# A change to a kernel

A Trainium2 kernel in raw Bass. Each change is traced through the code before it is run; then its result is given, and at the end why.

## The inputs

From the reference program:

~~~python
D_MODEL = 1024
BATCH = 1
SEQ = 256
DEPTH = 2
HEAD_DIM = 64
ROPE_THETA = 500000.0
ROT_DIM = HEAD_DIM // 4
GRID_W = 64
EPS = 1e-6
NEG_INF = -1e30
QBLK = 128
A_HEADS = 3 * D_MODEL // (4 * HEAD_DIM)
A_WIDTH = A_HEADS * HEAD_DIM
A_PATTERNS = ((128, 1), (512, 4), (2048, 16))
B_GROUP_DIM = 64
B_GROUPS = D_MODEL // (4 * B_GROUP_DIM)
B_WIDTH = B_GROUPS * B_GROUP_DIM
B_CHUNK = 128
EVEN_IN = 3 * A_WIDTH + 2 * B_WIDTH
C_HEADS = D_MODEL // (2 * HEAD_DIM)
C_Q_RANK = D_MODEL // 4
C_KV_RANK = D_MODEL // 8
C_NOPE = HEAD_DIM
C_ROPE = HEAD_DIM // 2
C_V = HEAD_DIM
D_HEADS = D_MODEL // (2 * HEAD_DIM)
D_KV_HEADS = 2
D_GROUP = D_HEADS // D_KV_HEADS
D_THETA = 10000.0
ODD_IN = C_Q_RANK + C_KV_RANK + C_ROPE + (D_HEADS + 2 * D_KV_HEADS) * HEAD_DIM
N_EXPERTS = 16
EC_FACTOR = 2
EXPERT_FF = 512
N_Q_HEADS = 8
N_KV_HEADS = 2
GROUP = N_Q_HEADS // N_KV_HEADS
WINDOW = 128
ATTN_BLOCK = WINDOW
Q_WIDTH = N_Q_HEADS * HEAD_DIM
KV_WIDTH = N_KV_HEADS * HEAD_DIM
def setup_inputs(seed=0):
    out = dict(first_inputs(seed))
    for name, value in second_inputs(seed + 1).items():
        if name != "x":
            out[name + "_2"] = value
    return out
def setup_inputs(seed=0):
    import zlib
    import numpy as np
    out = dict(_drawn_inputs(seed))
    spreads = {}
    factors = {'even_gmlp_norm': 2.966,
     'even_b_spatial': 2.881,
     'odd_cq_norm': 8.0,
     'odd_ckv_norm': 8.0,
     'odd_dq_norm': 8.0,
     'odd_dk_norm': 8.0,
     'norm_ffn1_2': 4.677,
     'norm_mix_2': 3.495,
     'norm_ffn2_2': 5.541,
     'attn_sinks_2': 18.126,
     'conv_ln_g_2': 22.343,
     'conv_ln_b_2': 23.126,
     'gate_a_b_2': 51.319,
     'gate_x_b_2': 33.801,
     'norm_final_2': 22.141,
     'conv_b_b_2': 8.0,
     'lru_conv_b_2': 4.944,
     'rel_bias_2': 3.226}
    for name, (base, spread) in spreads.items():
        noise = np.random.default_rng([zlib.crc32(name.encode()), seed]).standard_normal(out[name].shape)
        drawn = base * np.exp(spread * noise) if base else spread * noise
        out[name] = jnp.asarray(drawn.astype(out[name].dtype))
    for name, factor in factors.items():
        out[name] = (out[name] * factor).astype(out[name].dtype)
    return out
~~~

## The kernel

This version passes the check below. Parts that the changes do not touch are left out, as marked.

~~~python
from contextlib import ExitStack
import concourse.bass as bass
import numpy as np
from concourse import mybir
F32 = mybir.dt.float32
F32R = mybir.dt.float32r
ACT = mybir.ActivationFunctionType
ALU = mybir.AluOpType
AX = mybir.AxisListType
P = 128
T = 256
NT = T // P
D = 1024
KD = D // P
SLOT = 4096
# ... lines 16 to 21 left out
FT = FF // P
UNITS = 3 * FT
UNIT = SLOT // 4
NEAR = 64
SPLIT = 4
HD = 64
A_HEADS, C_HEADS, G_HEADS, S_HEADS = 12, 8, 8, 8
# ... lines 29 to 47 left out
    at, out = 0, {}
# ... lines 49 to 55 left out
def build(nc, stream, ahead, params, consts, buckets, final_rows, x_in, out):
    ctx = ExitStack()
    with ctx:
# ... lines 59 to 75 left out
        stat = sb("stat", [P, 256])
        kept_base = nc.sbuf_base
        kept_slot = sb("kept_slot", [P, SLOT])
        bank = [ctx.enter_context(nc.psum_tensor(f"bank{i}", [P, 512], F32)) for i in range(8)]
# ... lines 80 to 87 left out
        def region(at, shape):
            n = int(np.prod(shape))
            ap = W[:, at:at + n]
            if len(shape) == 2:
                return ap.rearrange("p (a b) -> p a b", a=shape[0])
            if len(shape) == 3:
                return ap.rearrange("p (a b c) -> p a b c", a=shape[0], b=shape[1])
            return ap
        def part(name, base, at, shape, past=0):
            return nc.alloc_sbuf_tensor_at(name, [P] + shape, F32R, offset=base + 4 * at + past)
        hT_hi = part("hT_hi", hT_base, 0, [KD, T])
        norm_lo, cat_lo = part("norm_lo", cat_base, 0, [KD, T]), part("cat_lo", xn_base, 0, [KD, T])
        near_both = nc.alloc_sbuf_tensor_at("near_both", [P, 2, KD, T], F32R, offset=hT_base - NEAR)
        near_lo, near_hi = near_both[:, 0, :, :], near_both[:, 1, :, :]
        act_hi, act_lo = (part(name, work_base, at, [2, T], NEAR) for name, at in (("act_hi", 3072), ("act_lo", 3584)))
        unit_hi, unit_lo = part("unit_hi", work_base, 5632, [SPLIT, UNIT]), part("unit_lo", work_base, 9728, [SPLIT, UNIT])
        rec_units = [[part(f"rec_unit{b}_{i}", base, at + i * UNIT, [UNIT]) for i in range(2)]
# ... lines 105 to 111 stand in the diff
        x_loaded = [sem("x0_loaded"), sem("x1_loaded")]
        first_in = [sem(f"first{u}_in") for u in range(3)]
# ... lines 114 to 130 left out
        turn_src = sem("turn_src")
# ... lines 132 to 139 left out
        squared = sem("squared")
        heads_out = sem("heads_out")
# ... lines 142 to 167 left out
        unit_used = sem("unit_used")
# ... lines 169 to 257 left out
        A_GROUPS = pair_groups([(lambda t, b=b: uA[:, t, A_QK + b * P:A_QK + (b + 1) * P], P, qkA[b]) for b in range(12)])
        uC = region(0, (NT, 1280))
# ... lines 260 to 266 stand in the diff
        row_scale = xnf[:, 0:T]
        cT = xnf[:, 0:768].rearrange("p (k t) -> p k t", k=3)
# ... lines 269 to 273 left out
        C1_GROUPS = [
            ([(uC[:, t, k * P:(k + 1) * P], k * T + t * P, P, P) for k in range(2) for t in range(NT)],
             [(cT[:, k, :], (P, k * T, T), cg[:, k:k + 1]) for k in range(2)]),
            ([(uC[:, t, 256:384], t * P, P, P) for t in range(NT)], [(cT[:, 2, :], (P, 0, T), cg[:, 2:3])]),
# ... lines 278 to 335 left out
        TURNS, TURN_AT = [], {}
# ... lines 337 to 344 left out
        TURN_DONE, totals = [], {}
        for name, (first, end) in TURN_AT.items():
# ... lines 347 to 350 left out
        def turn_pe(pe, name, lo=0, hi=None):
            first, end = TURN_AT[name]
            for g in range(first + lo, end if hi is None else first + hi):
                if g >= 4:
                    pe.wait_ge(*TURN_DONE[g - 4])
                for src, at, rows, cols in TURNS[g][0]:
                    out = bank[g % 4][0:rows, at:at + cols]
                    if name == "s1" and g == end - 1:
                        last = nc.tensor.matmul(out, src, flip, start=True, stop=True)
                    else:
                        last = nc.tensor.transpose(out, src, ident)
                last.then_inc(turned, 1)
        def turn_evac(eng, which, name, lo=0, hi=None):
            first, end = TURN_AT[name]
            for g in range(first + lo, end if hi is None else first + hi):
                if g % 2 != which:
                    continue
                eng.wait_ge(turned, g + 1)
                for dst, (rows, at, n), gain in TURNS[g][1]:
                    src = bank[g % 4][0:rows, at:at + n]
                    if which == 0:
                        last = nc.scalar.activation(dst, src, ACT.Copy, scale=1.0 if gain is None else gain)
                    elif gain is None:
                        last = nc.vector.tensor_copy(dst, src)
                    else:
                        last = nc.vector.tensor_scalar(dst, src, gain, None, ALU.mult)
                last.then_inc(turn_out[which], 1)
# ... lines 378 to 384 left out
        def split_evac(eng, which, name, j):
            g = TURN_AT[name][0] + j - CAT_FROM.get(name, 0)
            if which == 0:
                eng.wait_ge(turned, g + 1)
            else:
                eng.wait_ge(turn_hi, TURN_DONE[g][1])
            left_lo = cat_lo if name.startswith("cat") else norm_lo
            for kk in range(2):
                k = 2 * j + kk
                src = split_bank(name, g)[:, kk * T:(kk + 1) * T]
                if name in NEAR_TURNS:
                    high, low = near(near_hi, k), near(near_lo, k)
                else:
                    high, low = hT_hi[:, k, :], left_lo[:, k, :]
                gain = None if name.startswith("cat") else gains[:, int(name[1:]), k:k + 1]
                if which == 0:
                    last = nc.scalar.activation(high, src, ACT.Copy, scale=1.0 if gain is None else gain)
                elif gain is None:
                    last = nc.vector.tensor_tensor(low, src, high.bitcast(F32), ALU.subtract)
                else:
                    last = nc.vector.scalar_tensor_tensor(low, src, gain, high.bitcast(F32), ALU.mult,
                                                          ALU.subtract)
            last.then_inc(turn_lo if which else turn_hi, 1)
        def turns_out(eng, name):
            first, end = TURN_AT[name]
            for g in range(max(first, end - 2), end):
                eng.wait_ge(*TURN_DONE[g])
# ... lines 412 to 414 left out
            return max(3 * f, 1)
        def down_unit(f):
# ... lines 417 to 423 stand in the diff
        def low_count(name, u):
            return sum(1 for i in range(u + 1) if not slot_end(name, i))
        FOLLOWS_UNITS = ("ffn1", "ffn2")
        UNIT_BASE, LOW_BASE = {}, {}
        for name in STAGE_UNITS:
            UNIT_BASE[name] = sum(STAGE_UNITS[i] for i in UNIT_BASE)
            LOW_BASE[name] = sum(low_count(i, STAGE_UNITS[i] - 1) for i in LOW_BASE)
        def raw_unit(name, u):
# ... lines 432 to 439 stand in the diff
            return unit_hi[:, buffer(name, u), :]
        def low_buf(name, u):
            if name in ("r_in", "r_out"):
                return rec_units[(u + (16 if name == "r_out" else 0)) % 3][1][:, :]
            return unit_lo[:, buffer(name, u), :]
        def split_high(act, name, u, it=0):
            n = START[name] + u // 4
            if name == "a_in" and u < 3:
                act.wait_ge(first_in[u], 16)
            elif u % 4 == 0 or (name == "a_in" and u == 3):
                act.wait_ge(slot_in[n % RING], 16 * (n // RING + 1) + 16 * it)
            if u >= depth(name) or name in FOLLOWS_UNITS or name == "r_out":
                act.wait_ge(unit_used, UNIT_BASE[name] + u - depth(name) + 1 + PASS_UNITS * it)
            nc.scalar.activation(high_buf(name, u), raw_unit(name, u), ACT.Copy).then_inc(hi_done, 1)
        def split_low(v, name, u, it=0):
            n = START[name] + u // 4
            v.wait_ge(hi_done, UNIT_BASE[name] + u + 1 + PASS_UNITS * it)
            low = nc.vector.tensor_tensor(low_buf(name, u), raw_unit(name, u), high_buf(name, u).bitcast(F32),
                                          ALU.subtract)
            low.then_inc(slot_used[n % RING] if slot_end(name, u) else lo_done, 1)
        def high_ready(pe, name, u, it=0):
            pe.wait_ge(hi_done, UNIT_BASE[name] + u + 1 + PASS_UNITS * it)
        def low_ready(pe, name, u, it=0):
            n = START[name] + u // 4
            if slot_end(name, u):
                pe.wait_ge(slot_used[n % RING], n // RING + 1 + it)
            else:
                pe.wait_ge(lo_done, LOW_BASE[name] + low_count(name, u) + (PASS_UNITS - RING) * it)
# ... lines 468 to 470 left out
        def left_ready(pe, name, j):
# ... lines 472 to 476 left out
            else:
                pe.wait_ge(*TURN_DONE[TURN_AT[turns][0] + j - TURNED_FROM.get(turns, 0)])
        def plain(n, width, last=True):
# ... lines 480 to 508 left out
        def proj_bank(m, t):
            return bank[(4 if split_stage(m) else 0) + 2 * t + m % 2]
        def freed(m, t):
            return sum(1 for i in range(m + 1) if i not in UNCOUNTED and not (i in LAST_ADDS and (t == 1 or split_stage(i)[0] in TAILS)))
        def proj_pe(pe, name):
            for m in range(*PROJ_AT[name]):
                n, tiles, rhs, lhs, width, last_use = PROJ[m]
                loaded(pe, n)
                for t in range(NT):
                    if m >= 2 and m not in (PROJ_AT["c_up"][0], PROJ_AT["c_up"][0] + 1):
                        ge(pe, proj_free[t], freed(m - 2, t))
                    for k in range(tiles):
                        mm = nc.tensor.matmul(proj_bank(m, t)[:, 0:width], lhs(k, t), rhs(k),
                                              start=(k == 0), stop=(k == tiles - 1))
                    if t == 1 and last_use:
# ... lines 524 to 531 stand in the diff
                width = PROJ[m][4]
                for t in range(NT):
                    if m >= 2:
                        ge(pe, proj_free[t], freed(m - 2, t))
                if m in LAST_ADDS and name in TAILS and name != "r_out":
                    for t in range(NT):
                        for j in range(4):
                            u = 4 * (m - first) + j
                            high = high_buf(name, u).rearrange("p (k c) -> p k c", k=2)
                            low = low_buf(name, u).rearrange("p (k c) -> p k c", k=2)
                            high_ready(pe, name, u)
                            low_ready(pe, name, u)
                            for kk in range(2):
                                for left, right in ((left_hi, high), (left_lo, high), (left_hi, low)):
                                    mm = nc.tensor.matmul(proj_bank(m, t)[:, 0:width],
# ... lines 547 to 549 left out
                                                          skip_group_check=True)
                            if t == 1:
                                mm.then_inc(unit_used, 1)
# ... lines 553 to 557 left out
                for j in range(4):
                    u = 4 * (m - first) + j
                    high = high_buf(name, u).rearrange("p (k c) -> p k c", k=2)
                    low = low_buf(name, u).rearrange("p (k c) -> p k c", k=2)
# ... lines 562 to 564 left out
                    if name == "r_out" and u == 7:
                        low_ready(pe, name, u)
                        for t in range(NT):
# ... lines 568 to 572 left out
                            mm.then_inc(unit_used if t else tail_done, 1)
# ... lines 574 to 581 left out
                    for kk in range(2):
                        for t in range(NT):
                            mm = nc.tensor.matmul(proj_bank(m, t)[:, 0:width], left_hi[:, 2 * j + kk, t * P:(t + 1) * P],
                                                  low[:, kk, 0:width], start=False, stop=(j == 3 and kk == 1),
                                                  skip_group_check=True)
                    mm.then_inc(unit_used, 1)
                    if after is not None:
                        after(m - first, j)
        def split_proj(eng, which, name, dst=None, midway=None, after=None, among=None, evac=None, factor=None):
            first, end = PROJ_AT[name]
            part_of = split_low if which else split_high
            for j in range(4):
                if j == 2 and midway is not None:
                    midway()
                if j >= TURNED_FROM.get(SPLIT_PROJ[name], 0):
                    if evac is not None:
                        evac(eng, j)
                    elif name not in ("a_out", "s_out"):
                        split_evac(eng, which, SPLIT_PROJ[name], j)
                if j >= EARLY or name not in STAGE_AFTER.values():
                    part_of(eng, name, j)
            if factor is not None:
# ... lines 604 to 610 stand in the diff
                if dst is not None and dst(m - first) is not None:
                    proj_copy_one(eng, m, which, dst(m - first))
                if after is not None:
                    after(m - first)
# ... lines 615 to 621 stand in the diff
                eng.wait_ge(proj_done[t], sum(1 for i in range(m + 1)
                                              if not (t == 1 and PROJ[i][5]) and split_stage(i) is None))
        ROW_SCALED = {"a_in": "n0", "c_in": "n2"}
        def proj_copy_one(eng, m, t, dst, scalar=None):
            proj_out(eng, m, t)
            src = proj_bank(m, t)[:, 0:PROJ[m][4]]
# ... lines 628 to 630 left out
            row = ROW_SCALED.get(name)
# ... lines 632 to 648 left out
        def residual_add(v, name, rows_done=None):
# ... lines 650 to 786 left out
        def route_rows_pe(pe, p, q, t):
            pe.wait_ge(*(X_SOURCE[p] if t else PARTS[p][2]))
            for j in (2, 3):
                g = TURN_AT[f"n{q}"][0] + j
                pe.wait_ge(*TURN_DONE[g - 2 if t else g - 4])
# ... lines 792 to 940 left out
        def restore_pool(pool):
            pool.wait_ge(power_out, POWERS["f0"] + 1)
            pool.wait_ge(turned, TURN_AT["n4"][1])
# ... lines 944 to 950 left out
        def norm_pe(pe, q):
# ... lines 952 to 955 left out
            for g in range(first, end):
                if g >= 4:
                    pe.wait_ge(*TURN_DONE[g - 4])
# ... lines 959 to 1004 left out
        def turn_probs_pe(pe, name, i):
            g = PAIR_AT[name] + i
            pe.wait_ge(norm_done, g + 1)
            for hh in range(2):
                ge(pe, probsT_done, 2 * g - 1 + hh)
                for s in range(NT):
                    for t in range(NT):
                        mm = nc.tensor.transpose(bank[hh][:, s * T + t * P:s * T + (t + 1) * P],
                                                 PROBS[name][:, g % 3, hh, t * T + s * P:t * T + (s + 1) * P], ident)
                mm.then_inc(probs_turned, 1)
        def weigh_pe(pe, name, i):
            g, heads = PAIR_AT[name] + i, HEADS[name][2 * i:2 * i + 2]
            ge(pe, cat_low, g - 1)
            for s in range(NT):
                for hh in range(2):
                    if s == 0:
                        pe.wait_ge(probsT_done, 2 * g + hh + 1)
                    at = hh * NT * T + s * T
                    mm = nc.tensor.matmul(bank[2 + g % 2][64 * hh:64 * hh + 64, 0:T], heads[hh][2](s),
# ... lines 1024 to 1036 stand in the diff
                if i == 1 and name == "a":
                    pe.wait_ge(*TURN_DONE[TURN_AT["cat_a"][0]])
                if i >= 1:
                    weigh_pe(pe, name, i - 1)
            if before_last is not None:
                before_last()
            weigh_pe(pe, name, n - 1)
# ... lines 1044 to 1062 left out
                nc.scalar.activation(PROBS_T[name][:, g % 2, hh * 512:(hh + 1) * 512], bank[hh][:, :],
                                     ACT.Copy).then_inc(probsT_done, 1)
        def heads_hi_act(act, name, i):
# ... lines 1066 to 1075 stand in the diff
                    probsT_act(act, name, i - 1)
                if i >= 2:
                    heads_hi_act(act, name, i - 2)
            probsT_act(act, name, n - 1)
            heads_hi_act(act, name, n - 2)
            heads_hi_act(act, name, n - 1)
# ... lines 1082 to 1105 left out
        def norm_probs_dve(v, name, i):
# ... lines 1107 to 1112 left out
            for hh in range(2):
                for t in range(NT):
                    row, c = PROBS[name][:, g % 3, hh, t * T:(t + 1) * T], 2 * hh + t
                    last = nc.vector.tensor_scalar(row, row, rsum[:, c:c + 1], None, ALU.mult)
            last.then_inc(norm_done, 1)
        def heads_lo_dve(v, name, i):
            g = PAIR_AT[name] + i
# ... lines 1120 to 1126 stand in the diff
            if first is not None:
# ... lines 1128 to 1135 stand in the diff
                    heads_lo_dve(v, name, i - 2)
                if between is not None:
                    between(i)
            if last is not None:
                last(v)
            heads_lo_dve(v, name, n - 2)
            heads_lo_dve(v, name, n - 1)
        def rope(v, items, half, signal=None, at=TMP, scratch=W):
# ... lines 1144 to 1169 left out
        def a_mix_dve(v):
# ... lines 1171 to 1194 left out
            def gate_product():
                v.wait_ge(gating_done, 1)
                for g in range(4):
                    mixed = bank[0][:, g * P:(g + 1) * P].rearrange("p (t c) -> p t c", t=NT)
                    gu = gate_u[:, :, g * HD:(g + 1) * HD]
                    last = nc.vector.scalar_tensor_tensor(gu, mixed, pc("bs")[:, g:g + 1], gu, ALU.add, ALU.mult)
                last.then_inc(turn_src, 1)
            def after(c):
                if c == 1:
                    gate_norm()
                elif c == 2:
                    gate_scale()
                elif c == 3:
                    rotate()
                    gate_product()
# ... lines 1210 to 1216 stand in the diff
            nc.vector.memset(band[:, 2 * P:3 * P], 0.0)
            step(v, nc.vector.tensor_tensor(band[:, P:2 * P], band[:, P:2 * P], ident, ALU.subtract))
            step(v, nc.vector.tensor_scalar(band[:, P:2 * P], band[:, P:2 * P], TIE, -TIE, ALU.mult, ALU.add))
            split_proj(v, 1, "a_out")
            residual_add(v, "a_out", lambda: turn_evac(v, 1, "n1", 0, 2))
        def a_mix_act(act):
            def after(c):
# ... lines 1224 to 1227 left out
                elif c == 4:
# ... lines 1229 to 1232 left out
        def a_mix_pe(pe):
            def after(c, j):
# ... lines 1235 to 1244 left out
                elif c == 4:
                    pe.wait_ge(turn_src, 2)
                    turn_pe(pe, "a")
            split_proj_pe(pe, "a_in", after)
            projected(pe, "a_in")
            turns_out(pe, "a")
            def gated_turn():
                turn_pe(pe, "cat_a")
            attend_pe(pe, "a", gated_turn)
            split_proj_pe(pe, "a_out", rows_done=lambda: route_turn_pe(pe, 1, 1))
# ... lines 1255 to 1260 stand in the diff
            def latents():
                v.wait_ge(proj_free[0], freed(C_IN, 0))
                v.wait_ge(proj_free[1], freed(C_IN, 1))
                for t in range(NT):
                    for i, cols in enumerate((slice(0, 256), slice(256, 384))):
                        last = nc.vector.tensor_tensor_reduce(xnf[:, 768 + 384 * t + cols.start:768 + 384 * t + cols.stop], uC[:, t, cols],
                                                              uC[:, t, cols], 1.0, 0.0, ALU.mult, ALU.add,
                                                              stat[:, 80 + 2 * i + t:81 + 2 * i + t])
                step(v, last)
                nc.vector.tensor_scalar(stat[:, 80:82], stat[:, 80:82], 1.0 / 256, EPS, ALU.mult, ALU.add)
                nc.vector.tensor_scalar(stat[:, 82:84], stat[:, 82:84], 1.0 / 128, EPS, ALU.mult,
                                        ALU.add).then_inc(power_in, 1)
                for t in range(NT):
                    rope(v, [(uC[:, t, 384:416].unsqueeze(1), ropeC[:, 0, t, :], ropeC[:, 1, t, :])], 16, at=1536 + 64 * t, scratch=xnf)
                for t in range(NT):
                    nc.vector.tensor_copy(kc[:, t, :, HD:C_DIM],
                                          uC[:, t, 384:416].unsqueeze(1).to_broadcast([P, C_HEADS, C_DIM - HD]))
                v.wait_ge(power_out, POWERS["latents"] + 1)
                for t in range(NT):
                    nc.vector.tensor_scalar(uC[:, t, 0:256], uC[:, t, 0:256], stat[:, 104 + t:105 + t], None, ALU.mult)
                    last = nc.vector.tensor_scalar(uC[:, t, 256:384], uC[:, t, 256:384], stat[:, 106 + t:107 + t], None,
                                                   ALU.mult)
# ... lines 1283 to 1290 stand in the diff
            def head_rope(t, lo, hi):
                rope(v, [(uC[:, t, lo:hi].rearrange("p (h c) -> p h c", c=HD), ropeD[:, 0, t, :], ropeD[:, 1, t, :])],
                     16, at=768, scratch=xnf)
            def queries():
                for t in range(NT):
                    gained(t, 1)
                v.wait_ge(squared, 2)
                step(v, nc.vector.tensor_reduce(stat[:, 84:100], sq_q.rearrange("p t (h c) -> p (t h) c", c=HD), AX.X,
                                                ALU.add))
                nc.vector.tensor_scalar(stat[:, 84:100], stat[:, 84:100], 1.0 / HD, EPS, ALU.mult,
                                        ALU.add).then_inc(power_in, 1)
                v.wait_ge(heads_out, NT)
                head_rope(0, 512, 1024)
                v.wait_ge(proj_free[0], freed(C_IN + 3 + 1, 0))
                v.wait_ge(proj_free[1], freed(C_IN + 3 + 1, 1))
# ... lines 1306 to 1325 stand in the diff
                v.wait_ge(power_out, POWERS["heads_k"] + 1)
                for t in range(NT):
                    for b in range(4):
                        at = 1024 + (b // 2) * HD
                        last = nc.vector.tensor_scalar(dkk[:, t, b, :], uC[:, t, at:at + HD],
# ... lines 1331 to 1339 stand in the diff
                    split_evac(eng, 1, "n2", j)
# ... lines 1341 to 1354 stand in the diff
                    if c == 2:
                        last = nc.scalar.activation(uC[:, t, 1152:1280], src[:, P:2 * P], ACT.Copy, scale=rs)
                    last.then_inc(squared, 1)
            def after(c):
                if c == 1:
                    squares(1)
                    for m in range(*PROJ_AT["c_up"]):
                        if m == PROJ_AT["c_up"][1] - 1:
# ... lines 1363 to 1379 stand in the diff
                if c == 1 and j == 2:
                    pe.wait_ge(turn_src, 3)
                    turn_pe(pe, "c1")
# ... lines 1383 to 1399 stand in the diff
        def moe_slots(n0, e, first):
            back = sum(1 for at in HELD if not first or at < (e, 0))
# ... lines 1402 to 1409 left out
        route_bank = [[bank[4 + 2 * t + PROJ_AT[name][0] % 2] for t in range(NT)] for name in ("a_out", "c_out")]
        rank_bank = [[bank[5 + 2 * t - PROJ_AT[name][0] % 2] for t in range(NT)] for name in ("a_out", "c_out")]
# ... lines 1412 to 1417 left out
        def moe_pe(pe, l, n0):
# ... lines 1419 to 1425 left out
            for k in range(4):
                if k % 2 == 0:
                    pe.wait_ge(*TURN_DONE[turns + k // 2])
# ... lines 1429 to 1431 left out
            for t in range(NT):
                for k in range(4, KD):
                    if t:
                        pe.wait_ge(*TURN_DONE[turns + k // 2])
# ... lines 1436 to 1463 left out
            def group(g, first, final=False):
                seen = 4 * l + g
                later = 0 if first else 32 * (g - 1)
                for e in range(GRP):
# ... lines 1468 to 1480 left out
                    for half, n in enumerate((na, nb)):
# ... lines 1482 to 1484 left out
                        for kk in range(4):
                            for j in range(4):
                                mm = nc.tensor.matmul(bank[4 + e % 2][32 * j:32 * j + 32, 0:256],
# ... lines 1488 to 1490 left out
                                                      skip_group_check=True)
# ... lines 1492 to 1512 left out
                    for j in range(4):
# ... lines 1514 to 1517 left out
                        for i in range(4):
                            mm = nc.tensor.matmul(bank[7][32 * i:32 * i + 32, 0:256],
                                                  actT_e[:, e % 2, j * CAP:(j + 1) * CAP],
                                                  w[:, j, i * 256:(i + 1) * 256], start=(j == 0), stop=(j == 3),
                                                  skip_group_check=True)
# ... lines 1523 to 1536 left out
                for i in range(4):
                    half, t = divmod(i, 2)
                    mm = nc.tensor.matmul(bank[2 * t + half][:, :], pcur[:, t * P:(t + 1) * P],
                                          ybuf[:, half * 512:(half + 1) * 512], start=first, stop=True,
                                          skip_group_check=True)
# ... lines 1542 to 1709 left out
        def ffn_pe(pe, i):
# ... lines 1711 to 1714 left out
            def hidden(f, u, which, it):
                out = hidden_bank(f, which)[:, 0:T]
                high, low = parts(u)
# ... lines 1718 to 1724 left out
                mm.then_inc(unit_used, 1)
            def first_hidden():
                units = [(hidden_bank(0, which)[:, 0:T], *parts(u)) for which, u in enumerate((gate_unit(0), up_unit(0)))]
                def by_high(j):
                    pe.wait_ge(turn_hi, TURN_DONE[first + j][1])
# ... lines 1730 to 1733 left out
                def by_low(j):
                    pe.wait_ge(*TURN_DONE[first + j])
                    for k in (2 * j, 2 * j + 1):
                        for out, high, low in units:
                            mm = nc.tensor.matmul(out, high[:, k, :], near(near_lo, k), start=False, stop=(k == KD - 1))
                            if k == KD - 1:
                                mm.then_inc(unit_used, 1)
# ... lines 1741 to 1771 left out
            def down(f, it=0):
                u = down_unit(f)
                high, low = high_buf(name, u), low_buf(name, u)
                high_ready(pe, name, u, it)
                pe.wait_ge(ffn_act, base + f + 1 + PASS * it)
                if f == FT - 1:
                    low_ready(pe, name, u, it)
                    for i, (t, cols) in enumerate(FFN_ORDER[name]):
# ... lines 1780 to 1785 left out
                        mm.then_inc(unit_used if i == 3 else tail_done, 1)
# ... lines 1787 to 1801 left out
                mm.then_inc(unit_used, 1)
# ... lines 1803 to 1840 left out
        def ffn_dve(v, i):
            base, name = FT * i, f"ffn{i}"
            def scaled(f, which, it=0):
                u, out = (up_unit(f), up_f) if which else (gate_unit(f), silu_f)
                v.wait_ge(unit_used, UNIT_BASE[name] + u + 1 + PASS_UNITS * it)
                nc.vector.tensor_tensor(out[:, f % 2, :], hidden_bank(f, which)[:, 0:T], row_scale,
                                        ALU.mult).then_inc(ffn_scaled, 1)
            def product(f, it=0):
                if f >= 2:
                    v.wait_ge(unit_used, UNIT_BASE[name] + down_unit(f - 2) + 1 + PASS_UNITS * it)
# ... lines 1851 to 1884 left out
            for i, (t, cols) in enumerate(FFN_ORDER[name]):
                if i == 3:
                    v.wait_ge(unit_used, UNIT_BASE[name] + UNITS)
# ... lines 1888 to 1897 left out
        def s_mix_pe(pe):
            n0 = START["s_in"]
            places = [(n0, 0, P), (n0, 2 * P, 3 * P), (n0 + 1, 0, P), (n0 + 1, 2 * P, 3 * P)]
            for c, (n, av, ag) in enumerate(places):
# ... lines 1902 to 1904 left out
                for at, col in ((0, av), (T, ag)):
                    for k in range(KD):
                        if c == 0 and at == 0 and k % 2 == 0:
                            pe.wait_ge(*TURN_DONE[TURN_AT["n5"][0] + k // 2])
# ... lines 1909 to 1921 left out
            pe.wait_ge(wide_dve, 4)
            projected(pe, "s_in")
# ... lines 1924 to 1930 stand in the diff
            attend_pe(pe, "s")
            pe.wait_ge(conv_done, 1)
# ... lines 1933 to 1936 left out
            first, end = PROJ_AT["s_out"]
            for u, (c, j) in enumerate(MIXED_UNITS):
                high = high_buf("s_out", u).rearrange("p (k c) -> p k c", k=2)
                low = low_buf("s_out", u).rearrange("p (k c) -> p k c", k=2)
# ... lines 1941 to 1949 left out
                if (c, j) == MIXED_UNITS[-1]:
                    low_ready(pe, "s_out", u)
                    for t in range(NT):
                        for kk in range(2):
                            for left, right in ((hT_hi, high), (cat_lo, high), (hT_hi, low)):
                                mm = nc.tensor.matmul(proj_bank(first + c, t)[:, :], left[:, 2 * j + kk, t * P:(t + 1) * P],
                                                      right[:, kk, :], start=False, stop=(kk == 1 and right is low),
                                                      skip_group_check=True)
                        mm.then_inc(unit_used if t else tail_done, 1)
# ... lines 1959 to 1962 left out
                for kk in range(2):
                    for t in range(NT):
                        for left in (hT_hi, cat_lo):
                            nc.tensor.matmul(proj_bank(first + c, t)[:, :], left[:, 2 * j + kk, t * P:(t + 1) * P],
                                             high[:, kk, :], start=(j == 0 and kk == 0 and left is hT_hi), stop=False,
                                             skip_group_check=True)
# ... lines 1969 to 1973 left out
                mm.then_inc(unit_used, 1)
# ... lines 1975 to 2020 left out
        def s_mix_dve(v):
# ... lines 2022 to 2062 left out
            last.then_inc(turn_src, 1)
            turn_evac(v, 1, "s1")
            v.wait_ge(rows_in, 32)
            between = [107, 114, 120, 126, 128]
# ... lines 2067 to 2092 left out
        def conv_low(v, j):
            g = TURN_AT["cat_s"][0] + j - 2
            v.wait_ge(turn_hi, TURN_DONE[g][1])
            nc.vector.tensor_tensor(cat_lo[:, 2 * j:2 * j + 2, :], silu_s[:, 2 * j - 4:2 * j - 2, :],
                                    hT_hi[:, 2 * j:2 * j + 2, :].bitcast(F32), ALU.subtract).then_inc(turn_lo, 1)
# ... lines 2098 to 2100 left out
        def r_mix_pe(pe):
            turns = TURN_AT["n8"][0]
            def halves(g):
                for i in range(2):
                    u, out = 2 * g + i, bank[(g + 4) % 8][:, i * T:(i + 1) * T]
                    high = high_buf("r_in", u).rearrange("p (k c) -> p k c", k=KD)
                    low = low_buf("r_in", u).rearrange("p (k c) -> p k c", k=KD)
                    high_ready(pe, "r_in", u)
                    for k in range(KD):
                        if u == 0 and k % 2 == 0:
                            pe.wait_ge(*TURN_DONE[turns + k // 2])
# ... lines 2112 to 2116 left out
                    mm.then_inc(unit_used, 1)
# ... lines 2118 to 2142 left out
        def r_mix_act(act):
# ... lines 2144 to 2152 left out
            for g in range(4):
                act.wait_ge(unit_used, UNIT_BASE["r_in"] + 2 * g + 2)
# ... lines 2155 to 2159 left out
        def r_gelu_act(act, g):
            act.wait_ge(unit_used, UNIT_BASE["r_in"] + 2 * g + 10)
# ... lines 2162 to 2507 left out
def weight_stream(i):
    s = np.zeros((N_SLOTS, P, SLOT), np.float32)
    ahead = np.zeros((2 * AHEAD, P, SLOT), np.float32)
    def put(n, pieces):
        w, at = s[n].reshape(P, KD, 512), 0
        for m in pieces:
            w[:, :, at:at + m.shape[1]] = m.reshape(KD, P, -1).transpose(1, 0, 2)
            at += m.shape[1]
# ... lines 2516 to 2518 left out
    def experts(name, l):
        for e in range(E):
# ... lines 2521 to 2530 left out
            three[2].reshape(P, 4, D)[:] = i["moe_w_down"][l, e].reshape(4, P, D).transpose(1, 0, 2)
    def ffn(name, g, u, d):
        cut = lambda m, f: m[:, f * P:(f + 1) * P].reshape(KD, P, P).transpose(1, 0, 2).reshape(P, UNIT)
# ... lines 2534 to 2537 left out
        for n, m in enumerate(units):
            s[START[name] + n // 4][:, (n % 4) * UNIT:(n % 4 + 1) * UNIT] = m
    wide("a_in", np.roll(i["even_w_in"][0], 512, 1))
    wide("a_out", i["even_w_out"][0])
    experts("moe0", 0)
# ... lines 2543 to 2549 stand in the diff
    wide("c_out", i["odd_w_out"][0])
    experts("moe1", 1)
    ffn("ffn0", i["ffn1_wg_2"][0], i["ffn1_wu_2"][0], i["ffn1_wd_2"][0])
    w, n = i["even_w_in_2"][0], START["s_in"]
    a, g = (lambda c: w[:, 768 + c * P:896 + c * P]), (lambda c: w[:, 1280 + c * P:1408 + c * P])
    put(n, [a(0), g(0), a(1), g(1)])
    put(n + 1, [a(2), g(2), a(3), g(3)])
    put(n + 2, [w[:, 0:512]])
    put(n + 3, [w[:, 512:768]])
    w = i["even_w_out_2"][0].reshape(4, 2, P, 2, 512).transpose(3, 0, 2, 1, 4)
# ... lines 2560 to 2590 left out
~~~

## The check

Each version is built for the chip and then run in the instruction-level simulator with its race detector on. The run must end, and the outputs must be finite and agree with the reference within bounds. A version can fail by a data race, a semaphore race, a deadlock, NaN or inf, wrong values, a read of memory that it has not written, or a refusal by the build. The simulator fills memory that was never written with NaN and refuses most reads of bytes that still belong to an earlier tile. The race detector takes semaphore waits and drains, with what follows from them, as order. Queue order serves between TensorE's matmuls and transposes, except in the row-tile case below; on another engine it does not order a compute instruction's write after an earlier compute instruction's read, whatever the distance. It also counts as data races, when nothing orders them, two engines on one PSUM bank and 32-partition quadrant, reads included; two matmuls from different row tiles of one tiling mode into one bank and quadrant; and two Pool instructions in which different Q7 cores both read or both write the same 16 partitions, the cores being counted from each operand's start partition. A wait on an engine's compute instruction covers its earlier compute instructions. Most reads of SBUF or PSUM bytes last written under another tensor's name are refused, padding included.

## Change 1, to the kernel above

~~~diff
--- before.py
+++ after.py
@@ -105,7 +105,7 @@
                      for b, (base, at) in enumerate(((kept_base, 0), (kept_base, 2 * UNIT), (work_base, 12352)))]
         rec_left = part("rec_left", work_base, 2048, [KD, T])
         TMP = 14848 - 3072
-        PROBS = {"a": region(8704, (3, 2, NT * T)), "c": region(9728, (3, 2, NT * T)), "s": region(TMP, (3, 2, NT * T))}
+        PROBS = {"a": region(8704, (3, 2, NT * T)), "c": region(2560, (3, 2, NT * T)), "s": region(TMP, (3, 2, NT * T))}
         PROBS_T = {"a": region(11776, (2, 2 * NT * T)), "s": region(9728, (2, 2 * NT * T)), "c": cat}
         const_in = sem("const_in")
         params_in = sem("params_in")
@@ -260,7 +260,7 @@
         upq = region(2560, (NT, 768))
         kc = region(4096, (NT, C_HEADS, C_DIM))
         vC = region(13824, (NT, 512))
-        qcT = region(5632, (C_HEADS, T))
+        qcT = region(11776, (C_HEADS, T))
         kcT = region(7680, (C_HEADS, T))
         dT = [uC[:, b % 2, 512 + b // 2 * T:512 + (b // 2 + 1) * T] if b < 4 else uC[:, b % 2, 0:T] for b in range(6)]
         xnf = xn[:, :, :].rearrange("p a b -> p (a b)")
@@ -417,7 +417,7 @@
             return min(3 * f + 4, UNITS - 1)
         PASS = 8
         PASS_UNITS = 3 * PASS
-        STAGE_UNITS = {"a_in": 24, "a_out": 8, "c_in": 12, "c_out": 8, "ffn0": UNITS, "s_out": 8, "ffn1": UNITS,
+        STAGE_UNITS = {"a_in": 24, "a_out": 8, "c_in": 10, "c_out": 8, "ffn0": UNITS, "s_out": 8, "ffn1": UNITS,
                        "ffn2": UNITS, "r_in": 16, "r_out": 8, "ffn3": UNITS}
         def slot_end(name, u):
             return u % 4 == 3 or u == STAGE_UNITS[name] - 1
@@ -432,8 +432,9 @@
             return slot(START[name] + u // 4)[:, (u % 4) * UNIT:(u % 4 + 1) * UNIT]
         def depth(name):
             return 3 if name in ("r_in", "r_out") else SPLIT
+        FIRST_BUF = {"s_out": 2, "ffn1": 2}
         def buffer(name, u):
-            return (u if name == "ffn3" else UNIT_BASE[name] + u) % SPLIT
+            return (FIRST_BUF.get(name, 0) + u) % SPLIT
         def high_buf(name, u):
             if name in ("r_in", "r_out"):
                 return rec_units[(u + (16 if name == "r_out" else 0)) % 3][0][:, :]
@@ -524,8 +525,10 @@
                         release(mm, n)
                     else:
                         mm.then_inc(proj_done[t], 1)
-        def split_proj_pe(pe, name, after=None, rows_done=None):
+        def split_proj_pe(pe, name, after=None, rows_done=None, chunks=None):
             first, end = PROJ_AT[name]
+            if chunks is not None:
+                end = first + chunks
             left_lo = norm_lo if name in ("a_in", "c_in") else cat_lo
             left_hi = rec_left if name == "r_out" else hT_hi
             for m in range(first, end):
@@ -604,7 +607,7 @@
                 factor(eng)
             for m in range(first, end):
                 if m + 1 < end:
-                    for j in range(4):
+                    for j in range(min(4, STAGE_UNITS[name] - 4 * (m + 1 - first))):
                         part_of(eng, name, 4 * (m + 1 - first) + j)
                         if among is not None:
                             among(m - first, j)
@@ -615,7 +618,7 @@
         def proj_out(eng, m, t):
             if split_stage(m):
                 name, c = split_stage(m)
-                eng.wait_ge(unit_used, UNIT_BASE[name] + (6 + 2 * c if name == "s_out" else 4 * c + 4))
+                eng.wait_ge(unit_used, UNIT_BASE[name] + (6 + 2 * c if name == "s_out" else min(4 * c + 4, STAGE_UNITS[name])))
             elif t == 1 and PROJ[m][5]:
                 used(eng, PROJ[m][0])
             else:
@@ -1024,13 +1027,15 @@
                                           PROBS_T[name][:, g % 2, at:at + T], start=(s == 0), stop=(s == NT - 1),
                                           skip_group_check=True)
             mm.then_inc(heads_done, 1)
-        def attend_pe(pe, name, between=None, before_last=None):
+        def attend_pe(pe, name, between=None, before_last=None, keys_turn=None):
             n = PAIRS[name]
             scores_pe(pe, name, 0)
             scores_pe(pe, name, 1)
             if between is not None:
                 between()
             for i in range(n):
+                if i == 2 and keys_turn is not None:
+                    keys_turn()
                 if i + 2 < n:
                     scores_pe(pe, name, i + 2)
                 turn_probs_pe(pe, name, i)
@@ -1066,10 +1071,12 @@
             g = PAIR_AT[name] + i
             act.wait_ge(heads_done, g + 1)
             nc.scalar.activation(hT_hi[:, i, :], bank[2 + g % 2][:, 0:T], ACT.Copy).then_inc(cat_hi, 1)
-        def attend_act(act, name, between=None):
+        def attend_act(act, name, between=None, after_second=None):
             n = PAIRS[name]
             for i in range(n):
                 exp_act(act, name, i)
+                if i == 1 and after_second is not None:
+                    after_second()
                 if i == 0 and between is not None:
                     between()
                 if i >= 1:
@@ -1120,7 +1127,7 @@
             v.wait_ge(cat_hi, g + 1)
             nc.vector.tensor_tensor(cat_lo[:, i, :], bank[2 + g % 2][:, 0:T], hT_hi[:, i, :].bitcast(F32),
                                     ALU.subtract).then_inc(cat_low, 1)
-        def attend_dve(v, name, between=None, last=None, first=None, divided=None):
+        def attend_dve(v, name, between=None, last=None, first=None, divided=lambda i: None):
             n = PAIRS[name]
             masked_dve(v, name, 0)
             masked_dve(v, name, 1)
@@ -1128,8 +1135,7 @@
                 first()
             for i in range(n):
                 norm_probs_dve(v, name, i)
-                if i == 0 and divided is not None:
-                    divided()
+                divided(i)
                 if i + 2 < n:
                     masked_dve(v, name, i + 2)
                 if i >= 2:
@@ -1210,7 +1216,10 @@
                 elif c == 4:
                     turn_evac(v, 1, "a")
             split_proj(v, 1, "a_in", a_in_dst(1), after=after, factor=lambda eng: row_stats_dve(eng, "n0"))
-            attend_dve(v, "a", divided=lambda: split_evac(v, 1, "cat_a", 3))
+            def divided(i):
+                if i == 0:
+                    split_evac(v, 1, "cat_a", 3)
+            attend_dve(v, "a", divided=divided)
             nc.vector.memset(band[:, 0:P], -TIE)
             step(v, nc.vector.memset(band[:, 2 * P:3 * P], 1.0))
             step(v, nc.vector.tensor_tensor_scan(band[:, P:2 * P], band[:, 2 * P:3 * P], ident, 0.0, ALU.mult, ALU.add))
@@ -1255,6 +1264,8 @@
         ropeC = cc("ropeC").rearrange("p (n t c) -> p n t c", n=2, t=NT)
         ropeD = cc("ropeD").rearrange("p (n t c) -> p n t c", n=2, t=NT)
         C_IN = PROJ_AT["c_in"][0]
+        def last_cols(t):
+            return bank[3][:, t * T:(t + 1) * T]
         def c_up_dst(t):
             return lambda c: (upq[:, t, 0:512], upq[:, t, 512:768], kc[:, t, :, 0:HD], vC[:, t, :])[c]
         def c_mix_dve(v):
@@ -1283,8 +1294,9 @@
                 last.then_inc(turn_src, 1)
             def gained(t, c):
                 at, n = (512, 512) if c == 1 else (1024, P)
-                v.wait_ge(squared, 2 * (c - 1) + t + 1)
-                gain = nc.vector.scalar_tensor_tensor(uC[:, t, at:at + n], proj_bank(C_IN + c, t)[:, 0:n],
+                v.wait_ge(squared, t + 1 if c == 1 else 2 * NT)
+                src = proj_bank(C_IN + 1, t) if c == 1 else last_cols(t)
+                gain = nc.vector.scalar_tensor_tensor(uC[:, t, at:at + n], src[:, 0:n],
                                                       stat[:, RS + t:RS + t + 1], pc("dgain")[:, at - 512:at - 512 + n],
                                                       ALU.mult, ALU.mult)
                 return gain.then_inc(heads_out, 1)
@@ -1306,20 +1318,23 @@
                 for t in range(NT):
                     rope(v, [(upq[:, t, :].rearrange("p (h c) -> p h c", c=C_DIM)[:, :, HD:C_DIM], ropeC[:, 0, t, :],
                               ropeC[:, 1, t, :])], 16, turn_src if t else None, at=768 + 512 * t, scratch=xnf)
+            def query_scale():
                 v.wait_ge(turn_src, 4)
                 head_rope(1, 512, 1024)
                 v.wait_ge(power_out, POWERS["heads_q"] + 1)
                 for t in range(NT):
                     dv = uC[:, t, 512:1024].rearrange("p (h c) -> p h c", c=HD)
-                    nc.vector.tensor_tensor(dv, dv, stat[:, 108 + 8 * t:116 + 8 * t].unsqueeze(2)
-                                            .to_broadcast([P, 8, HD]), ALU.mult)
-            def keys():
+                    last = nc.vector.tensor_tensor(dv, dv, stat[:, 108 + 8 * t:116 + 8 * t].unsqueeze(2)
+                                                   .to_broadcast([P, 8, HD]), ALU.mult)
+                last.then_inc(turn_src, 1)
+            def key_sums():
                 for t in range(NT):
                     gained(t, 2)
                 step(v, nc.vector.tensor_reduce(stat[:, 100:104], sq_k.rearrange("p t (h c) -> p (t h) c", c=HD), AX.X,
                                                 ALU.add))
                 nc.vector.tensor_scalar(stat[:, 100:104], stat[:, 100:104], 1.0 / HD, EPS, ALU.mult,
                                         ALU.add).then_inc(power_in, 1)
+            def key_scale():
                 v.wait_ge(heads_out, 2 * NT)
                 for t in range(NT):
                     head_rope(t, 1024, 1152)
@@ -1331,9 +1346,12 @@
                                                        stat[:, 124 + 2 * t + b // 2:125 + 2 * t + b // 2], None, ALU.mult)
                 last.then_inc(turn_src, 1)
             def after(c):
-                (latents, queries, keys)[c]()
+                if c == 0:
+                    latents()
+                elif c == 1:
+                    queries()
             def among(c, j):
-                if c == 1 and j == 2:
+                if c == 1 and j == 1:
                     turn_evac(v, 1, "c1")
             def turned_out(eng, j):
                 if j >= EARLY:
@@ -1341,14 +1359,22 @@
             split_proj(v, 1, "c_in", lambda c: None if c else uC[:, 1, 0:416], after=after, among=among, evac=turned_out,
                        factor=lambda eng: row_stats_dve(eng, "n2"))
             turn_evac(v, 1, "c2")
-            attend_dve(v, "c", first=lambda: turn_evac(v, 1, "c3"))
+            def divided(i):
+                if i == 0:
+                    turn_evac(v, 1, "c3", 0, 2)
+                    key_sums()
+                elif i == 1:
+                    key_scale()
+                elif i == 2:
+                    turn_evac(v, 1, "c3", 2, 3)
+            attend_dve(v, "c", first=query_scale, divided=divided)
             split_proj(v, 1, "c_out")
             residual_add(v, "c_out", lambda: turn_evac(v, 1, "n3", 0, 2))
         def c_mix_act(act):
             def squares(c):
                 n = 512 if c == 1 else P
                 for t in range(NT):
-                    src = proj_bank(C_IN + c, t)
+                    src = proj_bank(C_IN + 1, t) if c == 1 else last_cols(t)
                     proj_out(act, C_IN + c, t)
                     rs = stat[:, RS + t:RS + t + 1]
                     last = nc.scalar.activation((sq_q if c == 1 else sq_k)[:, t, :], src[:, 0:n], ACT.Square, scale=rs)
@@ -1363,17 +1389,18 @@
                             act.wait_ge(*POWER_IN["heads_q"])
                         for t in range(NT):
                             proj_copy_one(act, m, t, c_up_dst(t)(m - PROJ_AT["c_up"][0]), scalar=True)
-                elif c == 2:
-                    squares(2)
             def among(c, j):
-                if c == 1 and j == 2:
+                if c == 1 and j == 1:
                     turn_evac(act, 0, "c1")
             def turned_out(eng, j):
                 if j >= EARLY:
                     split_evac(eng, 0, "n2", j)
             split_proj(act, 0, "c_in", lambda c: None if c else uC[:, 0, 0:416], after=after, among=among, evac=turned_out)
             turn_evac(act, 0, "c2")
-            attend_act(act, "c", lambda: turn_evac(act, 0, "c3"))
+            def last_heads():
+                squares(2)
+                turn_evac(act, 0, "c3")
+            attend_act(act, "c", after_second=last_heads)
             split_proj(act, 0, "c_out")
         def c_mix_pe(pe):
             def after(c, j):
@@ -1383,17 +1410,41 @@
                 elif c == 1 and j == 3:
                     turns_out(pe, "c1")
                     proj_pe(pe, "c_up")
-            split_proj_pe(pe, "c_in", after)
+            split_proj_pe(pe, "c_in", after, chunks=2)
             projected(pe, "c_up")
             pe.wait_ge(turn_src, 4)
             turn_pe(pe, "c2")
             turns_out(pe, "c2")
-            pe.wait_ge(heads_out, 2 * NT)
-            def head_turn():
+            pe.wait_ge(heads_out, NT)
+            def last_chunk():
+                for u in (8, 9):
+                    high = high_buf("c_in", u).rearrange("p (k c) -> p k c", k=4)
+                    low = low_buf("c_in", u).rearrange("p (k c) -> p k c", k=4)
+                    high_ready(pe, "c_in", u)
+                    for k in range(4):
+                        for t in range(NT):
+                            for left in (hT_hi, norm_lo):
+                                nc.tensor.matmul(last_cols(t), left[:, 4 * (u - 8) + k, t * P:(t + 1) * P], high[:, k, :],
+                                                 start=(u == 8 and k == 0 and t == 0 and left is hT_hi), stop=False,
+                                                 skip_group_check=True)
+                    low_ready(pe, "c_in", u)
+                    for k in range(4):
+                        for t in range(NT):
+                            mm = nc.tensor.matmul(last_cols(t), hT_hi[:, 4 * (u - 8) + k, t * P:(t + 1) * P], low[:, k, :],
+                                                  start=False, stop=(u == 9 and k == 3), skip_group_check=True)
+                    mm.then_inc(unit_used, 1)
+            def queries_turn():
+                last_chunk()
                 pe.wait_ge(turn_src, 5)
-                turn_pe(pe, "c3")
+                turn_pe(pe, "c3", 0, 2)
+                first = TURN_AT["c3"][0]
+                for g in (first, first + 1):
+                    pe.wait_ge(*TURN_DONE[g])
+            def keys_turn():
+                pe.wait_ge(turn_src, 6)
+                turn_pe(pe, "c3", 2, 3)
                 turns_out(pe, "c3")
-            attend_pe(pe, "c", head_turn)
+            attend_pe(pe, "c", queries_turn, keys_turn=keys_turn)
             split_proj_pe(pe, "c_out", rows_done=lambda: route_turn_pe(pe, 3, 3))
         router = pc("router").rearrange("p (l k e) -> p l k e", l=2, k=KD)
         iota = cc("iota")
@@ -1924,7 +1975,7 @@
             for t in range(NT):
                 mm = nc.tensor.matmul(bank[7][:, (1 - t) * P:(2 - t) * P], flip, uS[:, t, 640:768], start=True, stop=True)
             mm.then_inc(v_turned, 1)
-            pe.wait_ge(turn_src, 6)
+            pe.wait_ge(turn_src, 7)
             turn_pe(pe, "s1")
             turns_out(pe, "s1")
             pe.wait_ge(v_out, 1)
@@ -2543,7 +2594,9 @@
     w, n = i["odd_w_in"][0], START["c_in"]
     put(n, [w[:, 0:416]])
     put(n + 1, [w[:, 416:928]])
-    put(n + 2, [w[:, 928:1184]])
+    for j in range(2):
+        s[n + 2][:, j * UNIT:(j + 1) * UNIT].reshape(P, 4, 256)[:] = w[512 * j:512 * j + 512, 928:1184].reshape(4, P, 256)\
+            .transpose(1, 0, 2)
     n = START["c_up"]
     s[n][:, 0:1536].reshape(P, 2, 768)[:] = i["odd_w_cq_up"][0].reshape(2, P, 768).transpose(1, 0, 2)
     s[n][:, 1536:2560] = i["odd_w_ckv_up"][0].reshape(P, C_HEADS, 2, HD).transpose(0, 2, 1, 3).reshape(P, D)
~~~

### Trace

1. The hunks, in order.
- `PROBS["c"]` moves to `W` 2560..5632, over `upq` (2560..4096) and `kc` (4096..5632).
- `qcT` moves to 11776..13824.
- `STAGE_UNITS["c_in"]` goes from 12 to 10; later `UNIT_BASE` and `LOW_BASE` shift.
- `buffer` uses `FIRST_BUF` in place of `UNIT_BASE`.
- `split_proj_pe` gains `chunks`; `split_proj` and `proj_out` clamp unit counts.
- `attend_pe`, `attend_act`, `attend_dve` gain hooks; `divided` takes `i`; "a" is adapted.
- `last_cols(t)` is half of `bank[3]`; `gained` reads it and waits on `squared`.
- `queries` and `keys` split into `query_scale`, `key_sums`, `key_scale`; one more `turn_src` increment.
- `among` fires at `j == 1`; "c3" evacuations move later within attention, and `squares(2)` moves into it.
- PE: `chunks=2`, `heads_out` wait lowered to `NT`, new `last_chunk`, `queries_turn`, `keys_turn`.
- `s_mix_pe` waits `turn_src` 7; the host packs slot `n + 2` as two units of [4, 256].

2. Unit counts. `slot_end("c_in", u)` holds for 3, 7, 9, so three slots are still released. `low_count("c_in", 9)` is 7. `low_ready` for u = 8 waits on `lo_done`, for u = 9 on `slot_used`, as `split_low` increments them. PE increments `unit_used` 8 times in two chunks and twice in `last_chunk`: 10. `proj_out` for chunk 2 waits base + min(12, 10). The counts agree.

3. Buffers. Do the offsets keep cross-stage reuse safe? a_in, a_out, c_in have bases 0, 24, 32, all 0 mod 4, unchanged; c_out and ffn0 had 44 and 52 and stay at 0. The value of `UNITS` is left out. `FIRST_BUF` 2 for s_out and ffn1 reproduces the old value if `UNITS` is 2 mod 4 (s_out: 52 + 2; ffn1: 62 + `UNITS` − 2 + ... is resolved directly: old ffn1 base = 52 + U + 8, which is 2 mod 4; old ffn2 base = 60 + 2U, which is 0 mod 4). Consistent with that value. For `FOLLOWS_UNITS`, the wait is base + u − 3: ffn1 unit 0 takes buffer 2, s_out's unit 4 holds buffer (2+4)%4 = 2, and the wait base − 3 covers five s_out units. That matches.

4. Live unit buffers during attention. c_in units 8, 9 use buffers 0, 1: `unit_hi` 5632..7680, `unit_lo` 9728..11776, if `work_base` is `W`. `last_chunk` reads them after two score pairs. The old `qcT` (5632) and old `PROBS["c"]` (9728) sat there and are moved. `kcT` at 7680..9728 covers high buffers 2, 3; `qcT` at 11776 covers low buffers 2, 3. Those held units 6, 7, whose matmuls precede the "c2" transposes on PE, and the evacuation waits on `turned`. Ordered.

5. Hook reachability. ACT `among(m - first, j)` at c = 1 runs j = 0, 1 only, so `j == 1` is needed and reached. PE `after(1, 2)` waits `turn_src` 3 from `latents`, run at c = 0. `split_high` for u = 8 waits `unit_used` base + 5, u = 9 base + 6, both given before PE's `after(1, 2)`. Then ACT and DVE evacuate "c1", and `proj_out` for chunk 1 needs base + 8, given at j = 3 before `after`. No cycle.

6. `turn_src`. a: 2; latents 3; rope at t = 1 gives 4; `query_scale` 5; `key_scale` 6; s 7. PE waits 4, 5, 6, 7. Increments 4 and 5 are separated by `v.wait_ge(turn_src, 4)`; 5 and 6 by `key_sums`, whose `squared` wait follows PE's `last_chunk`, and by `turned` waits in `turn_evac`, which follow PE's wait for 5. Each wait has one meeting increment.

7. `PROBS["c"]` over `upq` and `kc`. These are read by "c2" transposes on PE; scores follow them in PE order and after `turns_out(pe, "c2")`, and the probability writes depend on scores. DVE's earlier rope reads of `upq` lie before increment 4, which PE waited on. Same tensor `W`. Ordered through PE; `masked_dve` and `exp_act` are left out.

8. `bank[3]` accumulation. The only `start` is at u = 8, k = 0, t = 0. The Trainium skill, "PSUM — Partial Sum Buffer", states that `first_mm` clears bits over the whole bank and later groups on disjoint columns overwrite; t = 1 uses columns 256..512. Shapes: `high[:, k, :]` is [128, 256], left index 4(u−8)+k runs 0..7, host rows 512j + 128k + p match. The last earlier readers of `bank[3]` are "c2" evacuations, covered by `turns_out`. `hT_hi` and `norm_lo` are overwritten only by head outputs, which follow `heads_done`. ACT's reads complete at `squared` 4 before both `gained(t, 2)`, so ACT and DVE do not share the bank.

9. Which banks do "c3" groups take? `bank[g % 4]` with `TURN_AT["c3"]` left out. If any of first, first+1, first+2 were 3 mod 4, `last_cols` would be overwritten with no wait on its readers. `attend_act` evacuates all even groups in one call after `exp_act(1)`. If first is even, ACT holds first and first+2; first+2 needs `turn_src` 6, after `norm_probs_dve(1)`; PE reaches `keys_turn` at i = 2, after `weigh_pe(0)`, which needs `probsT_act(0)`, issued after `last_heads`: a cycle. DVE's added `turn_evac(v, 1, "c3", 2, 3)` only has work when first is odd. First ≡ 3 collides at once; first ≡ 1 gives banks 1, 2, 3. The code shape points to first ≡ 1 mod 4.

10. With first ≡ 1, group first+1 writes `bank[2]`, evacuated by ACT, and PE waits both `TURN_DONE` before `turn_probs_pe(0)`. ACT needs `exp_act(1)` first, which needs only scores 0, 1 and masks. Group first+2 writes `bank[3]` at i = 2. DVE's `gained(t, 2)` reads precede increment 6, and `key_scale` waits `heads_out` 4; ACT's reads precede those. `weigh_pe(1)` into `bank[2 + g % 2]` comes later in i = 2, after `turns_out`. But `weigh_pe(0)` runs at i = 1, into `bank[2 + g % 2]` with g = `PAIR_AT["c"]`; 12 "a" heads give 6 pairs if "a" is first, so g = 6, `bank[2]`. Clear of `bank[3]`.

11. `sq_k` ordering. `key_sums` reduces `sq_k` after `squared` 4, covering both Squares. `dkk` placement is left out. `dT[4..5]` is `uC[:, ·, 0:T]`; `dT[0..3]` overwrites `uC` 512..1024 after its transposes only if the left-out groups keep sources disjoint, as in the unchanged first two groups.

12. `query_scale`: `head_rope(1, …)` is followed by the in-place multiply on the same columns; the same adjacency stood before, and `rope` is left out. `power_out` order stays latents, heads_q, heads_k; the producing engine is left out. Scores for pair 4 (grouped heads) are issued at i = 2 after `keys_turn`, which waits on all "c3" evacuations. With 8 pairs, `heads_hi_act` writes `hT_hi` after `last_chunk`.

13. Weighing. No printed line shows a fault. The riskiest access is the `keys_turn` transpose into `bank[3]` over `last_cols`, closed by `pe.wait_ge(turn_src, 6)`, with `turns_out(pe, "c3")` guarding the next weigh. Residual risk lies in left-out group indices and layouts, which would surface as a data race or deadlock. The forecast is a pass.

Verdict before the run: it passes the check (chance of passing: 66 in 100).

### Result

The version passed the check. It also gave the right result on a Trainium2 chip.

## Why change 1 passed

A near version failed with a data race:

~~~text
PsumBankConflict: PSUM bank conflict (core 0): DVE READ(bank3) and the earlier Activation READ(bank3) both use PSUM bank 3, partitions 0-31, and nothing orders them: the earlier instruction is Activation instruction #228 and engine DVE is only synchronized with Activation instructions through #226.
Prior Instruction I-762 : ACT Activation out=[dt.float32@work_set+2432:[[14848, 128], [1, 128]]] in=[dt.float32@bank3_set+384:[[512, 128], [1, 128]], 0, dt.float32@stat_set+71:[[256, 128], [1, 1]], 0] func=ActivationFunctionType.Copy  update:S[squared]++1
[cut]
~~~

From that version to this one:

~~~diff
--- before.py
+++ after.py
@@ -1295,5 +1295,5 @@
             def gained(t, c):
                 at, n = (512, 512) if c == 1 else (1024, P)
-                v.wait_ge(squared, 2 * (c - 1) + t + 1)
+                v.wait_ge(squared, t + 1 if c == 1 else 2 * NT)
                 src = proj_bank(C_IN + 1, t) if c == 1 else last_cols(t)
                 gain = nc.vector.scalar_tensor_tensor(uC[:, t, at:at + n], src[:, 0:n],
~~~

The exposed place is `bank[3]`. The change packs both token tiles of the last `c_in` chunk into it: `last_cols(t)` is `bank[3][:, t * T:(t + 1) * T]`. ScalarE reads it in `squares(2)` and VectorE in `gained(t, 2)`. `squares(1)` takes `squared` to 2, and `squares(2)` takes it to 3 after t = 0 and 4 after t = 1.

The near version waited on `2 * (c - 1) + t + 1`, which is 3 for c = 2, t = 0. VectorE could then read the first half of the bank while ScalarE still read the second. The message names that ScalarE instruction: I-762, the Copy from `bank3_set+384`, which is `src[:, P:2 * P]` of `last_cols(1)`, with `S[squared]++1`. It is #228, and VectorE was synchronized only through #226. The VectorE read is not printed; it is likely `gained(0, 2)`.

The rule stands in the message and in the Trainium skill, "PSUM — Partial Sum Buffer": two engines on one bank and quadrant collide, reads included, even on disjoint columns. The old wait also stands in the original kernel, where `proj_bank` gave each t its own bank through `2 * t`. The line `v.wait_ge(squared, t + 1 if c == 1 else 2 * NT)` holds both VectorE reads until 4. The near version on the chip: not run.

The trace in hindsight. Step 8 decided it: "ACT's reads complete at `squared` 4 before both `gained(t, 2)`". Another sentence of step 8 is false: `norm_lo` stands at `cat_base` and `PROBS_T["c"]` is `cat`, so `probsT_act` overwrites it, not the head outputs, whose low parts go to `cat_lo` at `xn_base`. The order still holds, because `probsT_act` copies what `turn_probs_pe` writes, and PE issues that after `last_chunk`. Step 9 is also wrong that a group first+2 in `bank[3]` would have no wait on the readers of `last_cols`: `pe.wait_ge(turn_src, 6)` covers them, as step 10 then finds.

Several steps rested on left-out lines. Step 3 assumed `UNITS` is 2 mod 4. Step 4 assumed `work_base` is `W`; the name `work_set` with row 14848 in the message supports it. Steps 9 and 10 inferred that the first "c3" group is 1 mod 4, and step 10 guessed `PAIR_AT["c"]` as 6. Steps 7, 11 and 12 left `masked_dve`, `exp_act`, `dkk` and `rope` unseen. The pass settles that none of these produced a race, deadlock or wrong value in the check; it does not confirm the guessed indices.

To carry over. When a change packs PSUM tiles that had a bank each into one bank and the same quadrants, recount every per-tile wait of a reader: unless the first engine's later reads are themselves ordered after the second engine's, the second engine's first read must be ordered after the first engine's last read of that bank and quadrant, not of its own columns.
